# A change to a kernel

A Trainium2 kernel in Tile. Each change is traced through the code before it is run; then its result is given, and at the end why.

## The inputs

From the reference program:

~~~python
D_MODEL = 2048
BATCH = 1
SEQ = 256
DEPTH = 1
N_META = 16
N_BRANCH = 4
BRANCH_WIDTH = D_MODEL // 4
LRU_WIDTH = BRANCH_WIDTH
LRU_HEADS = 4
LRU_BLOCK = LRU_WIDTH // LRU_HEADS
LRU_CONV = 4
LRU_C = 8.0
POOL_WINDOWS = (2, 4, 8, 16)
POOL_WIDTH = BRANCH_WIDTH
POOL_GROUP = POOL_WIDTH // len(POOL_WINDOWS)
HGRN_HEADS = 4
HGRN_KDIM = 128
HGRN_VDIM = BRANCH_WIDTH // HGRN_HEADS
HGRN_KWIDTH = HGRN_HEADS * HGRN_KDIM
HGRN_VWIDTH = HGRN_HEADS * HGRN_VDIM
HGRN_CHUNK = 64
DIFF_HEADS = 4
DIFF_HEAD_DIM = 64
DIFF_VDIM = 2 * DIFF_HEAD_DIM
DIFF_QK_WIDTH = DIFF_HEADS * 2 * DIFF_HEAD_DIM
DIFF_V_WIDTH = DIFF_HEADS * DIFF_VDIM
ATTN_BLOCK = 128
REL_BUCKETS = 32
REL_MAX_DIST = 128
FFN_HIDDEN = ((8 * D_MODEL // 3 + 255) // 256) * 256
SPLIT_WIDTHS = (LRU_WIDTH, LRU_WIDTH, POOL_WIDTH, HGRN_KWIDTH, HGRN_KWIDTH, HGRN_VWIDTH, HGRN_VWIDTH, DIFF_QK_WIDTH, DIFF_QK_WIDTH, DIFF_V_WIDTH, N_BRANCH * D_MODEL)
N_IN = sum(SPLIT_WIDTHS)
_first_inputs = setup_inputs
~~~

The reference program's inputs, by name, type and shape:

~~~text
x: float32 [1, 256, 2048]
meta_tokens: float32 [16, 2048]
rel_bias: float32 [32, 4]
hgrn_lower_bounds: float32 [1, 512]
norm_mix_pre: float32 [1, 2048]
norm_mix_post: float32 [1, 2048]
norm_ffn_pre: float32 [1, 2048]
norm_ffn_post: float32 [1, 2048]
w_in: float32 [1, 2048, 13312]
lru_conv_w: float32 [1, 4, 512]
lru_conv_b: float32 [1, 512]
lru_w_a: float32 [1, 4, 128, 128]
lru_b_a: float32 [1, 512]
lru_w_x: float32 [1, 4, 128, 128]
lru_b_x: float32 [1, 512]
lru_lambda: float32 [1, 512]
pool_w: float32 [1, 4, 128, 128]
pool_scale: float32 [1, 512]
hgrn_norm: float32 [1, 128]
diff_lambda: float32 [1, 4, 64]
diff_subln: float32 [1, 128]
w_branch: float32 [1, 4, 512, 2048]
w_out: float32 [1, 2048, 2048]
ffn_w_gu: float32 [1, 2048, 11264]
ffn_w_down: float32 [1, 5632, 2048]
~~~

## The kernel

This version passes the check below.

~~~python
import math
from contextlib import ExitStack, contextmanager
import numpy as np
import concourse.bass as bass
import concourse.tile as tile
from concourse import mybir
from concourse._compat import with_exitstack
F32 = mybir.dt.float32
F32R = mybir.dt.float32r
U32 = mybir.dt.uint32
AF = mybir.ActivationFunctionType
ALU = mybir.AluOpType
AX = mybir.AxisListType
P = 128
D = 2048
KC = D // P
NM = 16
NS = 256
T = NM + NS
H = 4
FF = 5632
NB = FF // 512
EPS = 1e-6
LAMBDA_INIT = 0.8 - 0.6 * math.exp(-0.3 * 0)
NEG = -1.0e30
LEVELS = (64, 32, 16, 8, 4, 2, 1)
NR = 400
N_WARM = 10
RSTD_AT = 4
N_WARM2 = 10
LAG = 2
ZW = H * T
C_NMIX, C_NFFN, C_CW, C_CB, C_BA, C_BX, C_LAM, C_PSC, C_LB, C_HN, C_SUB = (
    0, 16, 32, 48, 52, 56, 60, 64, 68, 72, 73)
NPRM = 74
K_ID, K_REV, K_MASK = 0, 128, 256
NCST = 256 + 64 * len(LEVELS)
LRU_X, LRU_G, POOL_U, HQ, HF, HI, HOG, DQ, DK, DV = range(10)
class Weights:
    def __init__(self, nc, pools, units, pairs):
        self.nc, self.units = nc, units
        self.raw, self.spl = pools
        self.ahead = 4
        self.order = [(i, h) for i in range(len(units)) for h in range(2)]
        for i in pairs:
            self.order[2 * i:2 * i + 4] = [(i, 0), (i + 1, 0), (i, 1), (i + 1, 1)]
        self.at = {x: n for n, x in enumerate(self.order)}
        self.loaded, self.parts = {}, {}
        self.loaded_to = self.split_to = 0
    def load(self, upto):
        while self.loaded_to < min(upto, len(self.units)):
            i = self.loaded_to
            t = self.loaded[i] = self.raw.tile([P, 2048], F32, tag="raw", name=f"raw{i}")
            w = 512 if i == 2 else 2048
            for c in range(0, 2048, w):
                self.nc.sync.dma_start(out=t[:, c:c + w], in_=self.units[i][:, c:c + w])
            self.loaded_to += 1
    def steps(self):
        i, h = self.order[self.split_to]
        self.split_to += 1
        self.load(i + 1)
        n = 2 if i < 3 else 1
        w = 1024 // n
        hi = self.spl.tile([P, 1024], F32R, tag="wh", name=f"wh{i}_{h}")
        lo = self.spl.tile([P, 1024], F32R, tag="wl", name=f"wl{i}_{h}")
        self.parts[i, h] = hi, lo
        for q in range(n):
            s = slice(q * w, (q + 1) * w)
            r = self.loaded[i][:, h * 1024 + q * w: h * 1024 + (q + 1) * w]
            self.last_hi = self.nc.scalar.activation(hi[:, s], r, AF.Copy)
            e = self.nc.gpsimd if i == 0 else self.nc.vector
            self.last_lo = e.tensor_tensor(lo[:, s], r, hi[:, s].bitcast(F32), op=ALU.subtract)
            yield
    def split(self, upto):
        while self.split_to < min(upto, len(self.order)):
            for _ in self.steps():
                pass
    def get(self, i):
        self.load(i + 4)
        self.split(max(self.at[i, 0], self.at[i, 1]) + 1 + self.ahead)
        return self.parts.pop((i, 0)), self.parts.pop((i, 1))
@with_exitstack
def hybrid_block(ctx: ExitStack, tc: tile.TileContext, xT, xtok, prm, cst, lw, dlam, relb, onehot,
                 wpost, w_in, w_g, w_br, w_out, w_gu, w_dn, out):
    nc = tc.nc
    cp = ctx.enter_context(tc.tile_pool(name="cp", bufs=1))
    xp = ctx.enter_context(tc.tile_pool(name="xp", bufs=1))
    rawp = ctx.enter_context(tc.tile_pool(name="rawp", bufs=3))
    splp = ctx.enter_context(tc.tile_pool(name="splp", bufs=5))
    zp = ctx.enter_context(tc.tile_pool(name="zp", bufs=17))
    gp = ctx.enter_context(tc.tile_pool(name="gp", bufs=6))
    tp = ctx.enter_context(tc.tile_pool(name="tp", bufs=2))
    pm = ctx.enter_context(tc.tile_pool(name="pm", bufs=4, space=bass.MemoryType.PSUM))
    px = ctx.enter_context(tc.tile_pool(name="px", bufs=4, space=bass.MemoryType.PSUM))
    dp = ctx.enter_context(tc.tile_pool(name="dp", bufs=1, space=bass.MemoryType.DRAM))
    V, S, G, PE = nc.vector, nc.scalar, nc.gpsimd, nc.tensor
    def z(name, shape=(P, ZW), dtype=F32):
        return zp.tile(list(shape), dtype, tag="z", name=name)
    def g4(name, shape=(P, 1024), dtype=F32):
        return gp.tile(list(shape), dtype, tag="g", name=name)
    def t4(name, shape=(P, 1024), dtype=F32):
        return tp.tile(list(shape), dtype, tag="t", name=name)
    def mm(name, shape=(P, 512)):
        return pm.tile(list(shape), F32, tag="mm", name=name)
    def mx(name, shape=(P, 512)):
        return px.tile(list(shape), F32, tag="mx", name=name)
    def small(name, shape, dtype=F32):
        return cp.tile(list(shape), dtype, tag=name, name=name)
    units = [w_in[p * 4 + b] for p in (HF, HQ, HI, HOG, DQ, DK, DV, LRU_X, LRU_G, POOL_U) for b in range(4)]
    n_branch = len(units)
    STASH = 6
    gate_order = [(n, k) for n in range(4) for k in range(4)]
    sched = [("gate", x) for x in gate_order[:STASH]]
    for n in range(4):
        sched.append(("proj", n))
        sched += [("gate", x) for x in gate_order[STASH + 4 * n:STASH + 4 * n + 4]]
    for kind, x in sched:
        if kind == "gate":
            i = 4 * (4 * x[1] + x[0])
            units += [w_g[i + g] for g in range(4)]
        else:
            units += [w_br[4 * k + x] for k in range(4)]
    u_out = len(units)
    units += [w_out[i] for i in range(16)]
    u_gu = len(units)
    for j in range(NB):
        units += [w_gu[4 * i + g] for i in (j, NB + j) for g in range(4)]
    u_dn = len(units)
    units += [w_dn[i] for i in range(44)]
    W = Weights(nc, (rawp, splp), units, (0,))
    prm_t = small("prm", [P, NPRM])
    nc.sync.dma_start(out=prm_t, in_=prm)
    def col(c, n=1):
        return prm_t[:, c:c + n]
    ones = small("ones", [P, P])
    G.memset(ones, 1.0)
    c_mh = small("c_mh", [P, 1])
    G.memset(c_mh, -0.5)
    tbl = small("tbl", [P, 1])
    S.activation(tbl, ones[:, :1], AF.Sqrt)
    warm = mx("warm")
    for i in range(N_WARM):
        PE.matmul(warm[:, :P], lhsT=ones, rhs=ones, start=True, stop=True)
    def rsqrt(out_, var, shape):
        G.tensor_tensor(out_, var, c_mh.broadcast_to(list(shape)), op=ALU.pow)
    xs = xp.tile([P, 2, KC, T], F32R, tag="xs", name="xs")
    xh, xl = xs[:, 0], xs[:, 1]
    xr = []
    raw = [rawp.tile([P, 2048], F32, tag="raw", name=f"raw{i}") for i in range(2)]
    for i in range(4):
        t = z(f"xr{i}", (P, 4, T))
        w = 2 if i == 0 else 4
        for j in range(0, 4, w):
            nc.sync.dma_start(out=t[:, j:j + w, :], in_=xT[:, 4 * i + j:4 * i + j + w, :])
            if j == 0:
                for k in range(2):
                    nc.sync.dma_start(out=raw[k][:, 512 * i:512 * i + 512], in_=units[k][:, 512 * i:512 * i + 512])
        xr.append(t)
    for k in range(2):
        W.loaded[k] = raw[k]
    W.loaded_to = 2
    W.load(3)
    cst_t = small("cst", [P, NCST])
    nc.sync.dma_start(out=cst_t, in_=cst)
    ident = cst_t[:, K_ID:K_ID + P]
    rev = cst_t[:, K_REV:K_REV + P]
    first = [W.steps() for _ in range(4)]
    for kc in range(KC):
        if kc % 4 == 0:
            for g in first[kc // 8 * 2:kc // 8 * 2 + 2]:
                next(g)
        r = xr[kc // 4][:, kc % 4, :]
        x_act = S.activation(xh[:, kc, :], r, AF.Copy, scale=col(C_NMIX + kc))
        x_dve = V.scalar_tensor_tensor(xl[:, kc, :], r, col(C_NMIX + kc), xh[:, kc, :].bitcast(F32),
                                       op0=ALU.mult, op1=ALU.subtract)
    for g in first:
        for _ in g:
            pass
    W.split(5)
    x_done = x_act, x_dve, W.last_hi, W.last_lo
    rstd = small("rstd", [P, T])
    rhalf = small("rhalf", [P, 2])
    sq = [z(f"xsq{i}", (P, 4, T)) for i in range(4)]
    for i in range(2):
        G.tensor_tensor(sq[i], xr[i], xr[i], op=ALU.mult)
    def make_rstd():
        for i in range(2, 4):
            S.activation(sq[i], xr[i], AF.Square)
        yield
        V.tensor_tensor(sq[0], sq[0], sq[1], op=ALU.add)
        V.tensor_tensor(sq[2], sq[2], sq[3], op=ALU.add)
        yield
        V.tensor_tensor(sq[0], sq[0], sq[2], op=ALU.add)
        V.tensor_tensor(sq[0][:, 0:2, :], sq[0][:, 0:2, :], sq[0][:, 2:4, :], op=ALU.add)
        V.tensor_tensor(sq[0][:, 0, :], sq[0][:, 0, :], sq[0][:, 1, :], op=ALU.add)
        yield
        yield
        yield
        ps = mx("ps_ssq")
        PE.matmul(ps[:, :T], lhsT=ones, rhs=sq[0][:, 0, :], start=True, stop=True)
        for t in range(2):
            PE.matmul(ps[:, T + t:T + t + 1], lhsT=sq[0][:, 0, NM + t * P:NM + (t + 1) * P], rhs=ones[:, :1], start=True, stop=True)
        V.tensor_scalar(out=rstd, in0=ps[:, :T], scalar1=1.0 / D, scalar2=EPS, op0=ALU.mult, op1=ALU.add)
        r0, r1 = sq[1][:, 0, :], sq[1][:, 1, :]
        S.activation(r0, rstd, AF.Sqrt)
        V.reciprocal(r0, r0)
        V.tensor_tensor(r1, r0, r0, op=ALU.mult)
        V.scalar_tensor_tensor(r1, r1, -0.5, rstd, op0=ALU.mult, op1=ALU.mult)
        V.scalar_tensor_tensor(rstd, r1, 1.5, r0, op0=ALU.add, op1=ALU.mult)
        V.tensor_scalar(out=rhalf, in0=ps[:, T:T + 2], scalar1=1.0 / D, scalar2=EPS, op0=ALU.mult, op1=ALU.add)
        rsqrt(rhalf, rhalf, (P, 2))
        V.tensor_scalar_mul(rhalf, rhalf, 0.5)
    def passes(ps, hi, l, c, v, kc, n_kc=KC):
        a, b = hi[:, c * P:(c + 1) * P], l[:, c * P:(c + 1) * P]
        first, last = kc == 0, kc == n_kc - 1
        if len(ps.shape) == 2:
            PE.matmul(ps, lhsT=a, rhs=v[:, 0, :], start=first, stop=False)
            PE.matmul(ps, lhsT=a, rhs=v[:, 1, :], start=False, stop=False)
            PE.matmul(ps, lhsT=b, rhs=v[:, 0, :], start=False, stop=last)
        elif last:
            PE.matmul(ps[:, 1, :], lhsT=b, rhs=v[:, 0, :], start=False, stop=False)
            PE.matmul(ps, lhsT=a, rhs=v, start=False, stop=True)
        else:
            PE.matmul(ps, lhsT=a, rhs=v, start=first, stop=False)
            PE.matmul(ps[:, 1, :], lhsT=b, rhs=v[:, 0, :], start=False, stop=False)
    def blocks(us, ps_aps, ranges):
        parts = [W.get(u) for u in us]
        for h in range(2):
            for c in range(8):
                kc = 8 * h + c
                for pt, ps_ap, (lo, n) in zip(parts, ps_aps, ranges):
                    passes(ps_ap, *pt[h], c, xs[:, :, kc, lo:lo + n], kc)
            if h == 0:
                mixers.tick()
    def block(ps_ap, u, lo, n):
        blocks([u], [ps_ap], [(lo, n)])
    def two(t):
        return t.rearrange("p (a n) -> p a n", a=2)
    def split_to(hi, lo, src, scale=None):
        if scale is None:
            i = S.activation(hi, src, AF.Copy)
            V.tensor_tensor(lo, src, hi.bitcast(F32), op=ALU.subtract)
        else:
            i = S.activation(hi, src, AF.Copy, scale=scale)
            V.scalar_tensor_tensor(lo, src, scale, hi.bitcast(F32), op0=ALU.mult, op1=ALU.subtract)
        return i
    zt = {}
    yt = {}
    def alloc_y(k):
        yt[k] = [z(f"y{k}_{i}", (P, 2, 2, NS), F32R) for i in range(2)]
    def put_y(k, src, scale=None, tok=slice(None)):
        for i, y in enumerate(yt[k]):
            split_to(y[:, 0, :, tok], y[:, 1, :, tok], src[:, 2 * i:2 * i + 2, :], scale)
    def R4(t):
        return t.rearrange("p (h t) -> p h t", h=H)
    def mixer_c():
        yield 1
        lbt = small("lbt", [P, 28])
        e0, lb, la_, l1b, omb = (lbt[:, 4 * i:4 * i + 4] for i in range(5))
        V.tensor_tensor(e0, col(C_LB, 4), col(C_LB, 4), op=ALU.subtract)
        S.activation(e0, e0, AF.Exp)
        yield
        V.reciprocal(lb, e0)
        V.tensor_tensor(lb, lb, e0, op=ALU.mult)
        V.tensor_tensor(lb, lb, lb, op=ALU.subtract)
        t5 = lbt[:, 20:24]
        V.tensor_scalar(out=t5, in0=lb, scalar1=0.0, scalar2=NEG, op0=ALU.is_equal, op1=ALU.mult)
        V.tensor_scalar_max(la_, lb, 1e-37)
        V.tensor_scalar(out=omb, in0=lb, scalar1=-1.0, scalar2=1.0, op0=ALU.mult, op1=ALU.add)
        yield 4
        f = zt[HF]
        m = z("c_m", (P, H, T))
        V.scalar_tensor_tensor(m, f, -1.0, f, op0=ALU.mult, op1=ALU.max)
        yield
        S.activation(m, m, AF.Exp, scale=-1.0)
        S.activation(m, m, AF.Ln, bias=1.0)
        S.activation(la_, la_, AF.Ln)
        S.activation(l1b, omb, AF.Ln)
        yield
        yield
        ls = z("c_ls", (P, H, T))
        V.tensor_tensor(la_, la_, t5, op=ALU.add)
        V.scalar_tensor_tensor(ls, f, 0.0, m, op0=ALU.min, op1=ALU.subtract)
        yield
        def bc(v):
            return v.unsqueeze(2).broadcast_to([P, H, T])
        k, dd = f, m
        V.tensor_tensor(k, ls, f, op=ALU.subtract)
        G.tensor_tensor(ls, ls, bc(l1b), op=ALU.add)
        yield
        S.activation(k, k, AF.Exp)
        G.tensor_tensor(dd, ls, bc(la_), op=ALU.subtract)
        yield
        V.scalar_tensor_tensor(dd, dd, -1.0, dd, op0=ALU.mult, op1=ALU.max)
        G.tensor_tensor(k, k, bc(omb), op=ALU.mult)
        yield
        S.activation(dd, dd, AF.Exp, scale=-1.0)
        V.tensor_tensor(ls, ls, bc(la_), op=ALU.max)
        S.activation(dd, dd, AF.Ln, bias=1.0)
        msk = z("c_msk", (P, H, T))
        G.memset(msk, 1.0)
        for t0 in (0, NM, NM + P):
            G.memset(msk[:, :, t0:t0 + 1], 0.0)
        yield
        yield
        V.tensor_tensor(ls, ls, dd, op=ALU.add)
        yield
        b = z("c_b", (P, H, T))
        flat = lambda t: t.rearrange("p h t -> p (h t)")
        V.tensor_tensor_scan(flat(b), flat(msk), flat(ls), 0.0, op0=ALU.mult, op1=ALU.add)
        yield 8
        q = zt[HQ]
        kR, bR, kA, bA = k[:, :, NM:], b[:, :, NM:], k[:, :, :NM], b[:, :, :NM]
        acc = z("c_acc", (P, 8, P))
        psd = [mx(f"psd{i}", (P, 4, P)) for i in range(2)]
        for i in range(8):
            h, c = i // 2, i % 2
            PE.matmul(psd[i // 4][:, i % 4, :], lhsT=kR[:, h, c * P:(c + 1) * P],
                      rhs=q[:, h, c * P:(c + 1) * P], start=True, stop=True)
        def halves(t, w):
            v = t.rearrange("p h (n a w) -> p h n a w", a=2, w=w)
            return v[:, :, :, 0, :], v[:, :, :, 1, :]
        def level_exp(w):
            e = z(f"c_e{w}", (P, H, NS))
            el, er = halves(e, w)
            bl, br = halves(bR, w)
            ref = bl[:, :, :, w - 1:w].broadcast_to([P, H, P // w, w])
            V.tensor_tensor(el, ref, bl, op=ALU.subtract)
            V.tensor_tensor(er, br, ref, op=ALU.subtract)
            S.activation(e, e, AF.Exp)
            return e
        def level_mul(e, w):
            el, er = halves(e, w)
            V.tensor_tensor(el, el, halves(kR, w)[0], op=ALU.mult)
            V.tensor_tensor(er, er, halves(q, w)[1], op=ALU.mult)
        def level_mm(e, w):
            ps = mx(f"psl{w}", (P, 8, 64 // w, w))
            e8 = e.rearrange("p h (c t) -> p (h c) t", c=2)
            for i in range(8):
                PE.matmul(ps[:, i], lhsT=e8[:, i, :], rhs=e8[:, i, :].rearrange("p (n a w) -> p n a w", a=2, w=w)[:, :, 1, :],
                          start=True, stop=True)
            return ps
        def level_put(ps, li, w):
            mk = cst_t[:, K_MASK + 64 * li:K_MASK + 64 * li + 64].bitcast(U32)
            mk = mk.rearrange("p (n w) -> p n w", w=w).unsqueeze(1).broadcast_to([P, 8, 64 // w, w])
            V.copy_predicated(acc.rearrange("p i (n a w) -> p i n a w", a=2, w=w)[:, :, :, 1, :], mk, ps)
        es, pss = {}, {}
        n = len(LEVELS)
        for i in range(n + 3):
            if i == 1:
                for j in range(2):
                    V.tensor_tensor(acc[:, 4 * j:4 * j + 4, :], psd[j], ident.unsqueeze(1).broadcast_to([P, 4, P]), op=ALU.mult)
            if 3 <= i:
                level_put(pss.pop(i - 3), i - 3, LEVELS[i - 3])
            if 2 <= i < n + 2:
                pss[i - 2] = level_mm(es.pop(i - 2), LEVELS[i - 2])
            yield
            if 1 <= i < n + 1:
                level_mul(es[i - 1], LEVELS[i - 1])
            if i < n:
                yield
                es[i] = level_exp(LEVELS[i])
            yield
        qe = z("c_qe", (P, H, NS))
        S.activation(qe, bR, AF.Exp)
        kb = z("c_kb", (P, 768))
        ke, ka, ka2 = R4(kb[:, :512]), R4(kb[:, 512:576]), R4(kb[:, 576:640])
        eb = kb[:, 640:644]
        bl4 = bR[:, :, P - 1:P]
        V.tensor_tensor(ke, bl4.broadcast_to([P, H, P]), bR[:, :, :P], op=ALU.subtract)
        V.tensor_tensor(ka, bA[:, :, NM - 1:NM].broadcast_to([P, H, NM]), bA, op=ALU.subtract)
        V.tensor_copy(eb.unsqueeze(2), bl4)
        yield
        G.tensor_tensor(qe, qe, q, op=ALU.mult)
        S.activation(kb[:, :576], kb[:, :576], AF.Exp)
        S.activation(eb, eb, AF.Exp)
        yield
        V.tensor_tensor(ke, ke, kR[:, :, :P], op=ALU.mult)
        G.tensor_tensor(ka, ka, kA, op=ALU.mult)
        G.tensor_tensor(ka2, ka, eb.unsqueeze(2).broadcast_to([P, H, NM]), op=ALU.mult)
        yield
        yield
        xa = z("c_xa", (P, 1024))
        psa = [mx(f"psa{i}", (NM, 2, NS)) for i in range(2)]
        for h in range(H):
            PE.matmul(psa[h // 2][:, h % 2, :P], lhsT=ka[:, h, :], rhs=qe[:, h, :P], start=True, stop=True)
            PE.matmul(psa[h // 2][:, h % 2, P:], lhsT=ka2[:, h, :], rhs=qe[:, h, P:], start=True, stop=True)
        yield
        for i in range(2):
            V.tensor_copy(xa[:NM, 512 * i:512 * i + 512], psa[i].rearrange("p h t -> p (h t)"))
        xa4 = R4(xa[:NM])
        xb = z("c_xb", (P, 1024))
        psb = mx("psb", (P, H, P))
        for h in range(H):
            PE.matmul(psb[:, h, :], lhsT=ke[:, h, :], rhs=qe[:, h, P:], start=True, stop=True)
        yield
        V.tensor_copy(xb[:, :512], psb.rearrange("p h t -> p (h t)"))
        xb4 = R4(xb[:, :512])
        yield 12
        v = zt[HI]
        pv = mx("pvA", (NM, H, P))
        for h in range(H):
            PE.transpose(out=pv[:, h, :], in_=v[:, h, :NM], identity=ident)
        yield
        V.tensor_copy(xb[:NM, 512:1024], pv.rearrange("p h t -> p (h t)"))
        va = R4(xb[:NM, 512:1024])
        vt = z("c_vt", (P, 2, H, P))
        for c in range(2):
            pv = mx(f"pv{c}", (P, H, P))
            for h in range(H):
                PE.transpose(out=pv[:, h, :], in_=v[:, h, NM + c * P:NM + (c + 1) * P], identity=ident)
            yield
            V.tensor_copy(vt[:, c], pv)
        yield
        on = z("c_on", (P, 2, H, P))
        st = small("c_st", [P, 16])
        po = []
        for c in range(2):
            ps = mx(f"po{c}", (P, H, P))
            for h in range(H):
                PE.matmul(ps[:, h, :], lhsT=acc[:, 2 * h + c, :], rhs=vt[:, c, h, :], start=True, stop=False)
                if c:
                    PE.matmul(ps[:, h, :], lhsT=xb4[:, h, :], rhs=vt[:, 0, h, :], start=False, stop=False)
                PE.matmul(ps[:, h, :], lhsT=xa4[:, h, c * P:(c + 1) * P], rhs=va[:, h, :], start=False, stop=True)
            yield
            S.activation(on[:, c], ps, AF.Square)
            po.append(ps)
        yield
        V.tensor_reduce(out=st[:, 0:8], in_=on.rearrange("p c h v -> p (c h) v"), axis=AX.X, op=ALU.add)
        V.tensor_scalar(out=st[:, 8:16], in0=st[:, 0:8], scalar1=1.0 / P, scalar2=EPS, op0=ALU.mult, op1=ALU.add)
        rsqrt(st[:, 8:16], st[:, 8:16], (P, 8))
        yield
        for c in range(2):
            V.tensor_tensor(on[:, c], po[c], st[:, 8 + 4 * c:12 + 4 * c].unsqueeze(2).broadcast_to([P, H, P]), op=ALU.mult)
        yield 16
        og = zt[HOG]
        th = z("c_th", (P, H, NS))
        S.activation(th, og, AF.Tanh, scale=0.5)
        hw = small("hw", [P, 1])
        V.tensor_scalar_mul(hw, col(C_HN), 0.5)
        yield
        V.scalar_tensor_tensor(th, th, 1.0, og, op0=ALU.add, op1=ALU.mult)
        for c in range(2):
            pt = mx(f"pt{c}", (P, H, P))
            for h in range(H):
                PE.transpose(out=pt[:, h, :], in_=on[:, c, h, :], identity=ident)
            yield
            sl = th[:, :, c * P:(c + 1) * P]
            V.scalar_tensor_tensor(sl, pt, hw, sl, op0=ALU.mult, op1=ALU.mult)
        yield
        alloc_y(2)
        put_y(2, th)
        yield
    lamt = small("lamt", [P, 4])
    def mixer_d():
        yield 12
        rb = small("rb", [32, H])
        nc.gpsimd.dma_start(out=rb, in_=relb)
        oh = z("d_oh", (32, T))
        nc.gpsimd.dma_start(out=oh, in_=onehot)
        dl = z("d_dl", (P, 256))
        nc.gpsimd.dma_start(out=dl, in_=bass.AP(tensor=dlam.tensor, offset=dlam.offset, ap=[[0, P], [1, 256]]))
        rr = z("d_rr", (H, NR))
        G.memset(rr, NEG)
        yield 16
        pr = mx("d_pr")
        PE.matmul(pr[:H, :T], lhsT=rb, rhs=oh, start=True, stop=True)
        d4 = dl.rearrange("p (i d) -> p i d", i=4)
        V.tensor_tensor(d4[:, 0, :], d4[:, 0, :], d4[:, 1, :], op=ALU.mult)
        V.tensor_tensor(d4[:, 1, :], d4[:, 2, :], d4[:, 3, :], op=ALU.mult)
        V.tensor_reduce(out=lamt[:, 0:2], in_=d4[:, 0:2, :], axis=AX.X, op=ALU.add)
        yield
        V.tensor_copy(rr[:, :T], pr[:H, :T])
        rd = dp.tile([H, NR], F32, tag="rd", name="rd")
        nc.gpsimd.dma_start(out=rd, in_=rr)
        S.activation(lamt[:, 0:2], lamt[:, 0:2], AF.Exp)
        yield
        V.tensor_tensor(lamt[:, 2:3], lamt[:, 1:2], lamt[:, 0:1], op=ALU.subtract)
        V.tensor_scalar_add(lamt[:, 2:3], lamt[:, 2:3], -LAMBDA_INIT)
        bias = []
        for c, (off, n) in enumerate(((128, NM + P), (0, T))):
            bt = z(f"d_bias{c}", (P, H, n))
            nc.gpsimd.dma_start(out=bt, in_=bass.AP(tensor=rd.tensor, offset=rd.offset + off, ap=[[1, P], [NR, H], [1, n]]))
            bias.append(bt)
        yield 24
        q, k = zt[DQ], zt[DK]
        st = small("d_st", [P, 48])
        od = z("d_on", (P, 2, H, P))
        vt = None
        lgs = {}
        def logits(c, n):
            lg = lgs[c] = [z(f"d_lg{c}{i}", (P, H, n)) for i in range(2)]
            todo = []
            for h in range(H):
                for m in range(2):
                    ps = mx(f"d_ps{c}{h}{m}")
                    pr_ = slice(64 * m, 64 * m + 64)
                    PE.matmul(ps[:, :n], lhsT=q[pr_, h, c * P:(c + 1) * P], rhs=k[pr_, h, :n], start=True, stop=True)
                    todo.append((m, h, ps))
                yield
                for m, h_, ps in todo:
                    V.tensor_tensor_reduce(out=lg[m][:, h_, :], in0=ps[:, :n], in1=bias[c][:, h_, :], scale=1.0, scalar=-3e38,
                                           op0=ALU.add, op1=ALU.max, accum_out=st[:, 4 * m + h_:4 * m + h_ + 1])
                todo = []
            V.tensor_scalar_mul(st[:, 8:16], st[:, 0:8], -1.0)
            yield
            for m in range(2):
                for h in range(H):
                    i = 4 * m + h
                    S.activation(lg[m][:, h, :], lg[m][:, h, :], AF.Exp, bias=st[:, 8 + i:9 + i],
                                 accum_out=st[:, 16 + i:17 + i])
                yield
            V.reciprocal(st[:, 24:32], st[:, 16:24])
            V.tensor_scalar(out=st[:, 28:32], in0=st[:, 28:32], scalar1=lamt[:, 2:3], scalar2=None, op0=ALU.mult)
            r0 = st[:, 24:28].unsqueeze(2).broadcast_to([P, H, n])
            G.tensor_tensor(lg[0], lg[0], r0, op=ALU.mult)
            yield
            for h in range(H):
                V.scalar_tensor_tensor(lg[0][:, h, :], lg[1][:, h, :], st[:, 28 + h:29 + h], lg[0][:, h, :],
                                       op0=ALU.mult, op1=ALU.add)
            yield
        for c, n in enumerate((NM + P, T)):
            yield from logits(c, n)
            if vt is None:
                yield 28
                v = zt[DV]
                va = z("d_va", (NM, H, P))
                pv = mx("d_pvA", (NM, H, P))
                for h in range(H):
                    PE.transpose(out=pv[:, h, :], in_=v[:, h, :NM], identity=ident)
                yield
                V.tensor_copy(va, pv)
                vt = z("d_vt", (P, 2, H, P))
                for cc in range(2):
                    pv = mx(f"d_pv{cc}", (P, H, P))
                    for h in range(H):
                        PE.transpose(out=pv[:, h, :], in_=v[:, h, NM + cc * P:NM + (cc + 1) * P], identity=ident)
                    yield
                    V.tensor_copy(vt[:, cc], pv)
            lg = lgs.pop(c)
            wt = z(f"d_wt{c}", (P, c + 1, H, P))
            wa = z(f"d_wa{c}", (NM, H, P))
            pw = mx(f"d_pwA{c}", (NM, H, P))
            for h in range(H):
                PE.transpose(out=pw[:, h, :], in_=lg[0][:, h, :NM], identity=rev)
            yield
            V.tensor_copy(wa, pw)
            for cc in range(c + 1):
                pw = mx(f"d_pw{c}{cc}", (P, H, P))
                for h in range(H):
                    PE.transpose(out=pw[:, h, :], in_=lg[0][:, h, NM + cc * P:NM + (cc + 1) * P], identity=rev)
                yield
                V.tensor_copy(wt[:, cc], pw)
            yield
            ps = mx(f"d_po{c}", (P, H, P))
            for h in range(H):
                PE.matmul(ps[:, h, :], lhsT=wa[:, h, :], rhs=va[:, h, :], start=True, stop=False)
                for cc in range(c + 1):
                    PE.matmul(ps[:, h, :], lhsT=wt[:, cc, h, :], rhs=vt[:, cc, h, :], start=False, stop=cc == c)
            yield
            S.activation(od[:, c], ps, AF.Square)
            yield
            V.tensor_reduce(out=st[:, 32 + 4 * c:36 + 4 * c], in_=od[:, c], axis=AX.X, op=ALU.add)
            rs = st[:, 40 + 4 * c:44 + 4 * c]
            V.tensor_scalar(out=rs, in0=st[:, 32 + 4 * c:36 + 4 * c], scalar1=1.0 / P, scalar2=EPS, op0=ALU.mult, op1=ALU.add)
            rsqrt(rs, rs, (P, 4))
            yield
            V.tensor_tensor(od[:, c], ps, rs.unsqueeze(2).broadcast_to([P, H, P]), op=ALU.mult)
            yield
        alloc_y(3)
        sw = small("sw", [P, 1])
        V.tensor_scalar_mul(sw, col(C_SUB), 1.0 - LAMBDA_INIT)
        for c in range(2):
            pt = mx(f"d_pt{c}", (P, H, P))
            for h in range(H):
                PE.transpose(out=pt[:, h, :], in_=od[:, c, h, :], identity=ident)
            yield
            sl = slice(c * P, (c + 1) * P)
            put_y(3, pt, sw, sl)
    def mixer_a():
        yield 24
        a = small("a_sp", [P, 32])
        e, s, s2, po, sp, m8, p8, hb = (a[:, 4 * i:4 * i + 4] for i in range(8))
        lam = col(C_LAM, 4)
        V.scalar_tensor_tensor(e, lam, -1.0, lam, op0=ALU.mult, op1=ALU.max)
        V.tensor_scalar_min(e, e, 87.0)
        yield
        S.activation(e, e, AF.Exp, scale=-1.0)
        yield
        V.tensor_scalar_add(s, e, 2.0)
        V.reciprocal(s, s)
        V.tensor_tensor(s, s, e, op=ALU.mult)
        V.tensor_tensor(s2, s, s, op=ALU.mult)
        V.tensor_scalar(out=po, in0=s2, scalar1=2.0 / 17, scalar2=2.0 / 15, op0=ALU.mult, op1=ALU.add)
        for c in (13, 11, 9, 7, 5, 3, 1):
            V.tensor_tensor(po, po, s2, op=ALU.mult)
            V.tensor_scalar_add(po, po, 2.0 / c)
        V.tensor_tensor(po, po, s, op=ALU.mult)
        V.tensor_scalar(out=sp, in0=lam, scalar1=-1.0, scalar2=0.0, op0=ALU.mult, op1=ALU.max)
        V.tensor_tensor(sp, sp, po, op=ALU.add)
        V.tensor_scalar_mul(m8, sp, -8.0)
        V.tensor_scalar_mul(p8, sp, 8.0)
        V.tensor_scalar_mul(hb, col(C_BX, 4), 0.5)
        yield 32
        u = zt[LRU_X]
        xc = z("a_xc", (P, H, T))
        for b in range(4):
            cw = [col(C_CW + 4 * b + j) for j in range(4)]
            V.tensor_scalar(out=xc[:, b, :], in0=u[:, b, :], scalar1=cw[3], scalar2=col(C_CB + b), op0=ALU.mult, op1=ALU.add)
            for j in (2, 1, 0):
                sh = 3 - j
                V.scalar_tensor_tensor(xc[:, b, sh:], u[:, b, :T - sh], cw[j], xc[:, b, sh:], op0=ALU.mult, op1=ALU.add)
            yield
        r = z("a_r", (P, H, T))
        ti = z("a_i", (P, H, T))
        for b in range(4):
            ps = mx(f"a_pr{b}")
            PE.matmul(ps[:, :T], lhsT=lwt(b), rhs=xc[:, b, :], start=True, stop=True)
            ps2 = mx(f"a_pi{b}")
            PE.matmul(ps2[:, :T], lhsT=lwt(4 + b), rhs=xc[:, b, :], start=True, stop=True)
            yield
            V.tensor_scalar(out=r[:, b, :], in0=ps[:, :T], scalar1=col(C_BA + b), scalar2=-80.0, op0=ALU.add, op1=ALU.max)
            S.activation(ti[:, b, :], ps2[:, :T], AF.Tanh, bias=hb[:, b:b + 1], scale=0.5)
        yield
        S.activation(r, r, AF.Exp, scale=-1.0)
        V.scalar_tensor_tensor(ti, ti, 1.0, xc, op0=ALU.add, op1=ALU.mult)
        yield
        V.tensor_scalar_add(r, r, 1.0)
        for b in range(4):
            V.reciprocal(r[:, b, :], r[:, b, :])
            yield
        th, aa = xc, z("a_a", (P, H, T))
        for b in range(4):
            S.activation(aa[:, b, :], r[:, b, :], AF.Exp, scale=m8[:, b:b + 1])
        yield
        for b in range(4):
            S.activation(th[:, b, :], r[:, b, :], AF.Tanh, scale=p8[:, b:b + 1])
        a2 = r
        G.tensor_tensor(a2, aa, aa, op=ALU.mult)
        yield
        yield
        V.scalar_tensor_tensor(a2, a2, 1.0, th, op0=ALU.add, op1=ALU.mult)
        V.tensor_scalar_max(a2, a2, 1e-37)
        yield
        f2 = lambda t: t.rearrange("p h t -> p (h t)")
        S.activation(a2, a2, AF.Sqrt)
        G.memset(aa[:, :, 0:1], 0.0)
        yield
        yield
        V.scalar_tensor_tensor(ti, a2, 0.5, ti, op0=ALU.mult, op1=ALU.mult)
        hh = a2
        V.tensor_tensor_scan(f2(hh), f2(aa), f2(ti), 0.0, op0=ALU.mult, op1=ALU.add)
        yield 36
        g = zt[LRU_G]
        w = z("a_w", (P, H, NS))
        G.tensor_tensor(w, g, g, op=ALU.mult)
        yield
        V.tensor_scalar(out=w, in0=w, scalar1=0.044715, scalar2=1.0, op0=ALU.mult, op1=ALU.add)
        V.tensor_tensor(w, w, g, op=ALU.mult)
        yield
        S.activation(w, w, AF.Tanh, scale=math.sqrt(2.0 / math.pi))
        yield
        V.scalar_tensor_tensor(w, w, 1.0, g, op0=ALU.add, op1=ALU.mult)
        V.tensor_tensor(w, w, hh[:, :, NM:], op=ALU.mult)
        yield
        alloc_y(0)
        put_y(0, w, 0.5)
    def mixer_b():
        yield 40
        u = zt[POOL_U]
        s = z("b_s", (P, H, T))
        s2 = z("b_s2", (P, H, T))
        pl = z("b_p", (P, H, NS))
        G.tensor_tensor(s[:, :, 1:], u[:, :, 1:], u[:, :, :T - 1], op=ALU.add)
        yield
        G.tensor_tensor(s2[:, 1:, 3:], s[:, 1:, 3:], s[:, 1:, 1:T - 2], op=ALU.add)
        V.scalar_tensor_tensor(pl[:, 0, :], s[:, 0, NM:], 1.0 / 2, u[:, 0, NM:], op0=ALU.mult, op1=ALU.subtract)
        yield
        G.tensor_tensor(s[:, 2:, 7:], s2[:, 2:, 7:], s2[:, 2:, 3:T - 4], op=ALU.add)
        V.scalar_tensor_tensor(pl[:, 1, :], s2[:, 1, NM:], 1.0 / 4, u[:, 1, NM:], op0=ALU.mult, op1=ALU.subtract)
        yield
        G.tensor_tensor(s2[:, 3, 15:], s[:, 3, 15:], s[:, 3, 7:T - 8], op=ALU.add)
        V.scalar_tensor_tensor(pl[:, 2, :], s[:, 2, NM:], 1.0 / 8, u[:, 2, NM:], op0=ALU.mult, op1=ALU.subtract)
        yield
        V.scalar_tensor_tensor(pl[:, 3, :], s2[:, 3, NM:], 1.0 / 16, u[:, 3, NM:], op0=ALU.mult, op1=ALU.subtract)
        alloc_y(1)
        for i in range(0, 4, 2):
            yield
            pss = []
            for j in (i, i + 1):
                ps = mx(f"b_ps{j}")
                PE.matmul(ps[:, :NS], lhsT=lwt(8 + j), rhs=pl[:, j, :], start=True, stop=True)
                pss.append(ps)
            yield
            for j, ps in zip((i, i + 1), pss):
                y = yt[1][j // 2]
                split_to(y[:, 0, j % 2, :], y[:, 1, j % 2, :], ps[:, :NS], col(C_PSC + j))
    @contextmanager
    def behind(*instructions):
        with ExitStack() as es:
            for i in instructions:
                es.enter_context(tc.issue_after(i.ins))
            yield
    class Mixers:
        def __init__(self):
            self.gens = [[g, 0] for g in (mixer_c(), mixer_d(), mixer_a(), mixer_b())]
            self.done = 0
        def tick(self, width=2):
            with behind(*x_done):
                next(rs, None)
            n = 0
            for e in list(self.gens):
                if e[1] <= self.done:
                    try:
                        with behind(*x_done):
                            e[1] = next(e[0]) or 0
                    except StopIteration:
                        self.gens.remove(e)
                    n += 1
                    if n == width:
                        return
    rs = make_rstd()
    mixers = Mixers()
    lwz = None
    def lwt(k):
        return lwz[k // 6][:, k % 6, :]
    def evacuate(p, b, ps, lo, n):
        if n == T:
            V.tensor_tensor(zt[p][:, b, :], ps[:, :n], rstd[:, lo:lo + n], op=ALU.mult)
            return
        o, r = zt[p][:, b, :], rstd[:, lo:lo + n]
        ps = two(ps)
        if p == DQ:
            o = o.rearrange("p (c t) -> p c t", c=2)[:, :, ::-1]
            r = r.rearrange("p (c t) -> p c t", c=2)
            hi, lo = (ps[:, k, :].rearrange("p (c t) -> p c t", c=2) for k in range(2))
        else:
            hi, lo = ps[:, 0, :], ps[:, 1, :]
        S.activation(o, lo, AF.Copy)
        V.tensor_tensor(o, hi, o, op=ALU.add)
        V.scalar_tensor_tensor(o, o, 0.125 if p == DQ else 1.0, r, op0=ALU.mult, op1=ALU.mult)
    held = []
    for i in range(n_branch):
        p, b = (HF, HQ, HI, HOG, DQ, DK, DV, LRU_X, LRU_G, POOL_U)[i // 4], i % 4
        real = p in (HQ, HOG, DQ, LRU_G)
        lo, n = (NM, NS) if real else (0, T)
        if b == 0:
            zt[p] = z(f"z{p}", (P, H, n))
        if i == 0:
            pair = [mm(f"ps_b{k}") for k in range(2)]
            blocks([0, 1], [t[:, :T] for t in pair], [(0, T)] * 2)
        elif i >= 2:
            ps = mx(f"ps_b{i}") if i < RSTD_AT else mm(f"ps_b{i}")
            block(two(ps) if real else ps[:, :n], i, lo, n)
        if i < 2:
            ps = pair[i]
        if i < RSTD_AT:
            held.append((p, b, ps, lo, n))
        else:
            evacuate(p, b, ps, lo, n)
        if i == RSTD_AT - 1:
            for h in held:
                evacuate(*h)
        if i == 26:
            lwz = [z(f"lw{j}", (P, 6, P)) for j in range(2)]
            for j in range(2):
                nc.gpsimd.dma_start(out=lwz[j], in_=lw[:, 6 * j:6 * j + 6, :])
        mixers.done = i + 1
        mixers.tick()
    gates = {}
    mgh, mgl = [None] * 4, [None] * 4
    u = n_branch
    def xstat(ps, u0, n_units, lhs, apart=0, tick=None):
        apart = min(apart, n_units)
        steps = [(g, h, t) for g in range(n_units - apart) for h in range(2) for t in range(2)]
        steps += [(g, h, t) for t in range(2) for g in range(n_units - apart, n_units) for h in range(2)]
        got = {}
        for g, h, t in steps:
            if g not in got:
                got[g] = W.get(u0 + g)
            for c in range(2):
                kc = 4 * g + 2 * h + c
                product(ps[t], *lhs(kc, t), got[g][h], c, kc == 0, kc == 4 * n_units - 1)
            if tick and t:
                tick()
    def product(ps, a, b, parts, c, first, last):
        wh, wl = (w[:, c * 512:(c + 1) * 512] for w in parts)
        PE.matmul(ps, lhsT=a, rhs=wh, start=first, stop=False)
        PE.matmul(ps, lhsT=b, rhs=wh, start=False, stop=False)
        PE.matmul(ps, lhsT=a, rhs=wl, start=False, stop=last)
    def tok(t):
        return slice(t * P, (t + 1) * P)
    def to_channels(name, src, hi, lo, scale=None):
        for i in range(2):
            pt = mx(f"{name}{i}", (P, 2, NS))
            for c in range(2):
                for t in range(2):
                    o = (2 * i + c) * P
                    PE.transpose(out=pt[:, c, tok(t)], in_=src[:, t, o:o + P], identity=ident)
            split_to(hi[:, 2 * i:2 * i + 2, :], lo[:, 2 * i:2 * i + 2, :], pt, scale)
    def do_gate(n, k, u):
        gt = gates[n, k] = g4(f"gt{n}{k}", (P, 2, 512))
        ps = [mm(f"ps_g{n}{k}{t}") for t in range(2)]
        xstat(ps, u, 4, lambda kc, t: (xs[:, 0, kc, NM + t * P:NM + (t + 1) * P], xs[:, 1, kc, NM + t * P:NM + (t + 1) * P]),
              tick=mixers.tick)
        for t in range(2):
            S.activation(gt[:, t, :], ps[t], AF.Tanh, scale=rhalf[:, t:t + 1])
        return u + 4
    def do_proj(n, u):
        gts = [gates.pop((n, k)) for k in range(4)]
        for k in range(4):
            ps = [(mm, mx)[k % 2](f"ps_p{n}{k}{t}") for t in range(2)]
            y = yt[k]
            xstat(ps, u + k, 1, lambda kc, t: (y[kc // 2][:, 0, kc % 2, tok(t)], y[kc // 2][:, 1, kc % 2, tok(t)]))
            for t in range(2):
                V.scalar_tensor_tensor(gts[k][:, t, :], gts[k][:, t, :], 1.0, ps[t], op0=ALU.add, op1=ALU.mult)
            if k % 2:
                G.tensor_tensor(gts[k - 1], gts[k - 1], gts[k], op=ALU.add)
        G.tensor_tensor(gts[0], gts[0], gts[2], op=ALU.add)
        mgh[n] = z(f"mgh{n}", (P, 4, NS), F32R)
        mgl[n] = z(f"mgl{n}", (P, 4, NS), F32R)
        return u + 4, lambda: to_channels(f"pt_m{n}", gts[0], mgh[n], mgl[n], 0.5)
    turns = []
    for kind, x in sched:
        while kind == "proj" and mixers.gens:
            mixers.tick()
        if kind == "gate":
            u = do_gate(*x, u)
            while turns:
                turns.pop()()
        else:
            u, turn_m = do_proj(x, u)
            turns.append(turn_m)
    assert u == u_out
    wb = [z(f"wb{i}", (P, 1024)) for i in range(2)]
    for i in range(2):
        nc.gpsimd.dma_start(out=wb[i], in_=bass.AP(tensor=wpost.tensor, offset=wpost.offset + 1024 * i, ap=[[0, P], [1, 1024]]))
    xt = []
    for i in range(4):
        t = z(f"xt{i}", (P, 1024))
        nc.gpsimd.dma_start(out=t, in_=xtok[:, i // 2, (i % 2) * 1024:(i % 2 + 1) * 1024])
        xt.append(t)
    st = small("st", [P, 32])
    def mean_eps(dst, src):
        V.tensor_reduce(out=dst, in_=src, axis=AX.X, op=ALU.add)
        V.tensor_scalar(out=dst, in0=dst, scalar1=1.0 / D, scalar2=EPS, op0=ALU.mult, op1=ALU.add)
    def last_root(dst, src, base):
        V.tensor_scalar(out=dst, in0=src, scalar1=1.0 / D, scalar2=base, op0=ALU.mult, op1=ALU.add)
        rsqrt(dst, dst, (P, 1))
    def c1(i):
        return st[:, i:i + 1]
    hd = dp.tile([2, P, D], F32, tag="hd", name="hd")
    def weigh(n, t):
        hs = h1[2 * t + n // 2][:, (n % 2) * 512:(n % 2 + 1) * 512]
        V.tensor_tensor(hs, ps[t], wb[n // 2][:, (n % 2) * 512:(n % 2 + 1) * 512], op=ALU.mult)
    def last_turn():
        while turns:
            turns.pop()()
    for n in range(4):
        ps = [mm(f"ps_o{n}{t}") for t in range(2)]
        if n == 3:
            W.ahead = 3
        xstat(ps, u_out + 4 * n, 4, lambda kc, t: (mgh[kc // 4][:, kc % 4, tok(t)], mgl[kc // 4][:, kc % 4, tok(t)]), 1,
              last_turn)
        if n == 0:
            h1 = [z(f"h1_{j}", (P, 1024)) for j in range(4)]
        if n < 3:
            for t in range(2):
                jk = t4(f"jk{n}{t}", (P, 512))
                S.activation(jk, ps[t], AF.Square, accum_out=c1(4 * t + n))
                weigh(n, t)
                if n == 2:
                    mean_eps(c1(24 + t), st[:, 4 * t:4 * t + 3])
    def residual(t, lo, n):
        i, s = 2 * t + lo // 1024, slice(lo % 1024, lo % 1024 + n)
        return V.scalar_tensor_tensor(h1[i][:, s], h1[i][:, s], c1(8 + t), xt[i][:, s], op0=ALU.mult, op1=ALU.add)
    def residual2(t, lo, n):
        i, s = 2 * t + lo // 1024, slice(lo % 1024, lo % 1024 + n)
        S.activation(h1[i][:, s], h1[i][:, s], AF.Copy, scale=c1(8 + t))
        G.tensor_tensor(h1[i][:, s], h1[i][:, s], xt[i][:, s], op=ALU.add)
    h2 = xp.tile([P, 2, KC, NS], F32R, tag="xs", name="h2")
    h2h, h2l = h2[:, 0], h2[:, 1]
    def h2_at(kc, t):
        return h2h[:, kc, tok(t)], h2l[:, kc, tok(t)]
    def keep_warm(name, n):
        ps = mx(name)
        for i in range(n):
            PE.matmul(ps[:, :P], lhsT=ones, rhs=ones, start=True, stop=True)
    def turn(k0):
        pt = mx(f"pt_h{k0}", (P, 2, NS))
        for t in range(2):
            if k0 == 0 and t == 1:
                keep_warm("warm2", N_WARM2)
            for c in range(2):
                o = ((k0 + c) % 8) * P
                PE.transpose(out=pt[:, c, t * P:(t + 1) * P], in_=h1[2 * t + k0 // 8][:, o:o + P], identity=ident)
        return pt
    first_ps = [mm(f"ps_f0g{t}") for t in range(2)]
    with tc.manual_schedule(engines={mybir.EngineType.DVE, mybir.EngineType.Activation, mybir.EngineType.PE}):
        for t in range(2):
            jk = t4(f"jk3{t}", (P, 512))
            S.activation(jk, ps[t], AF.Square, accum_out=c1(4 * t + 3))
            last_root(c1(8 + t), c1(4 * t + 3), c1(24 + t))
            residual(t, 0, 256)
            if t == 0:
                residual(0, 256, 256)
                residual(0, 512, 512)
        later = {0: [lambda: residual(1, 256, 256), lambda: residual(1, 512, 512)],
                 1: [lambda: residual2(0, 1024, 512), lambda: residual2(1, 1024, 512), lambda: weigh(3, 0)],
                 2: [lambda: weigh(3, 1)],
                 3: [lambda: residual2(0, 1536, 512), lambda: residual2(1, 1536, 512)]}
        for p in range(8 + LAG):
            if p < 8:
                pt = turn(2 * p)
                for c in range(2):
                    last = S.activation(h2h[:, 2 * p + c, :], pt[:, c, :], AF.Copy, scale=col(C_NFFN + 2 * p + c))
                for f in later.get(p, ()):
                    f()
                if 2 <= p < 7:
                    W.split(W.split_to + 1)
                for c in range(2):
                    kc = 2 * p + c
                    V.scalar_tensor_tensor(h2l[:, kc, :], pt[:, c, :], col(C_NFFN + kc), h2h[:, kc, :].bitcast(F32),
                                           op0=ALU.mult, op1=ALU.subtract)
            if p >= LAG:
                for kc in (2 * (p - LAG), 2 * (p - LAG) + 1):
                    for t in range(2):
                        product(first_ps[t], *h2_at(kc, t), W.parts[u_gu + kc // 4, kc // 2 % 2], kc % 2, kc == 0, kc == KC - 1)
    W.ahead = 4
    for t in range(2):
        for j in range(2):
            i = 2 * t + j
            nc.gpsimd.dma_start(out=hd[t, :, 1024 * j:1024 * j + 1024], in_=h1[i])
    def ffn_root():
        for t in range(2):
            for j in range(4):
                i, s = 2 * t + j // 2, slice(j % 2 * 512, j % 2 * 512 + 512)
                S.activation(xt[i][:, s], h1[i][:, s], AF.Square, accum_out=c1(4 * t + j))
            mean_eps(c1(10 + t), st[:, 4 * t:4 * t + 4])
        rsqrt(st[:, 10:12], st[:, 10:12], (P, 2))
    hid_h, hid_l = [], []
    def gate_part(j, ps):
        ft = t4(f"ft{j}", (P, 2, 512))
        for t in range(2):
            S.activation(ft[:, t, :], ps[t], AF.Silu, scale=c1(10 + t))
        return ft
    def swiglu(j, ft, ps):
        for t in range(2):
            V.scalar_tensor_tensor(ft[:, t, :], ps[t], c1(10 + t), ft[:, t, :], op0=ALU.mult, op1=ALU.mult)
        for k, lst in ((2 * j, hid_h), (2 * j + 1, hid_l)):
            lst.append((z if k < 17 else g4)(f"hid{k}", (P, 4, NS), F32R))
        return lambda: to_channels(f"pt_f{j}", ft, hid_h[j], hid_l[j])
    with behind(last):
        ffn_root()
    for j in range(NB):
        if j == 0:
            for g in range(4):
                for h in range(2):
                    del W.parts[u_gu + g, h]
            ps = first_ps
        else:
            ps = [mm(f"ps_f{j}g{t}") for t in range(2)]
            xstat(ps, u_gu + 8 * j, 4, h2_at, tick=last_turn)
        ft = gate_part(j, ps)
        ps = [mm(f"ps_f{j}u{t}") for t in range(2)]
        xstat(ps, u_gu + 8 * j + 4, 4, h2_at)
        turns.append(swiglu(j, ft, ps))
    yb = xp.tile([P, 4, D], F32, tag="xs", name="yb")
    y2, hb_ = yb[:, 0:2], yb[:, 2:4]
    nc.gpsimd.dma_start(out=hb_, in_=hd.rearrange("t p d -> p t d"))
    for n in range(4):
        wt = t4(f"wf{n}", (P, 1024))
        nc.gpsimd.dma_start(out=wt[:, :512], in_=bass.AP(tensor=wpost.tensor, offset=wpost.offset + D + 512 * n, ap=[[0, P], [1, 512]]))
        ps = [mm(f"ps_d{n}{t}") for t in range(2)]
        xstat(ps, u_dn + 11 * n, 11, lambda kc, t: (hid_h[kc // 4][:, kc % 4, tok(t)], hid_l[kc // 4][:, kc % 4, tok(t)]),
              2 if n == 3 else 1, last_turn)
        for t in range(2):
            S.activation(wt[:, 512:], ps[t], AF.Square, scale=c1(10 + t), accum_out=c1(16 + 4 * t + n))
            if n == 3:
                last_root(c1(28 + t), c1(16 + 4 * t + n), c1(26 + t))
            V.scalar_tensor_tensor(y2[:, t, 512 * n:512 * n + 512], ps[t], c1(10 + t), wt[:, :512], op0=ALU.mult, op1=ALU.mult)
            if n == 2:
                mean_eps(c1(26 + t), st[:, 16 + 4 * t:19 + 4 * t])
            if n == 3:
                for j in range(4):
                    s = slice(512 * j, 512 * j + 512)
                    if t == 1 and j == 3:
                        S.activation(y2[:, t, s], y2[:, t, s], AF.Copy, scale=c1(28 + t))
                        G.tensor_tensor(y2[:, t, s], y2[:, t, s], hb_[:, t, s], op=ALU.add)
                    else:
                        V.scalar_tensor_tensor(y2[:, t, s], y2[:, t, s], c1(28 + t), hb_[:, t, s], op0=ALU.mult, op1=ALU.add)
                    nc.sync.dma_start(out=out[t, :, s], in_=y2[:, t, s])
def _bucket():
    n = np.arange(T)
    nf = np.maximum(n, 1).astype(np.float32)
    large = 16 + (np.log(nf / np.float32(16)) / np.float32(math.log(8.0)) * np.float32(16)).astype(np.int32)
    return np.where(n < 16, n, np.minimum(large, 31))
def _constants():
    c = np.zeros((P, NCST), np.float32)
    c[:, K_ID:K_ID + P] = np.eye(P, dtype=np.float32)
    c[:, K_REV:K_REV + P] = np.eye(P, dtype=np.float32)[::-1]
    s = np.arange(P)
    for i, w in enumerate(LEVELS):
        j = np.arange(64)
        tt = (j // w) * 2 * w + w + j % w
        ok = (s[:, None] // (2 * w) == tt[None, :] // (2 * w)) & (s[:, None] // w % 2 == 0)
        c[:, K_MASK + 64 * i:K_MASK + 64 * (i + 1)] = ok
    oh = np.zeros((32, T), np.float32)
    oh[_bucket()[::-1], np.arange(T)] = 1.0
    return c, oh
def _host(a):
    f = np.ascontiguousarray
    x, meta = a["x"][0], a["meta_tokens"]
    xa = np.concatenate([meta, x], 0)
    prm = np.zeros((P, NPRM), np.float32)
    def put(c, v):
        v = v.reshape(-1, P).T
        prm[:, c:c + v.shape[1]] = v
    put(C_NMIX, a["norm_mix_pre"][0])
    put(C_NFFN, a["norm_ffn_pre"][0])
    prm[:, C_CW:C_CW + 16] = a["lru_conv_w"][0].reshape(4, 4, P).transpose(2, 1, 0).reshape(P, 16)
    put(C_CB, a["lru_conv_b"][0])
    put(C_BA, a["lru_b_a"][0])
    put(C_BX, a["lru_b_x"][0])
    put(C_LAM, a["lru_lambda"][0])
    put(C_PSC, a["pool_scale"][0])
    put(C_LB, a["hgrn_lower_bounds"][0])
    put(C_HN, a["hgrn_norm"][0])
    put(C_SUB, a["diff_subln"][0])
    cst, oh = _constants()
    lw = np.concatenate([a["lru_w_a"][0], a["lru_w_x"][0], a["pool_w"][0]], 0).transpose(1, 0, 2)
    def stationary(w):
        return f(w.reshape(KC, P, -1, P).transpose(2, 1, 0, 3)).reshape(-1, P, 2048)
    def moving(w):
        k = w.shape[0]
        return f(w.reshape(k // 512, 4, P, -1, 512).transpose(3, 0, 2, 1, 4)).reshape(-1, P, 2048)
    w_in = a["w_in"][0]
    return {
        "xT": f(xa.T.reshape(KC, P, T).transpose(1, 0, 2)),
        "xtok": f(x.reshape(2, P, D).transpose(1, 0, 2)),
        "prm": prm, "cst": cst, "lw": f(lw), "dlam": f(a["diff_lambda"][0].reshape(1, 256)),
        "relb": f(a["rel_bias"]), "onehot": oh,
        "wpost": f(np.stack([a["norm_mix_post"][0], a["norm_ffn_post"][0]])),
        "w_in": stationary(w_in[:, :40 * P]), "w_g": moving(w_in[:, 40 * P:]),
        "w_br": np.concatenate([moving(w) for w in a["w_branch"][0]], 0), "w_out": moving(a["w_out"][0]),
        "w_gu": moving(a["ffn_w_gu"][0]), "w_dn": moving(a["ffn_w_down"][0]),
    }
def kernel(**inputs):
    import concourse.bacc as _bacc
    from concourse.bass_utils import run_bass_kernel_spmd as _run
    arrays = _host({k: np.asarray(v) for k, v in inputs.items()})
    nc = _bacc.Bacc("TRN2", target_bir_lowering=False, num_devices=1)
    args, named = [], {}
    for name, a in arrays.items():
        named[f"in_{name}"] = a
        args.append(nc.dram_tensor(f"in_{name}", a.shape, mybir.dt.from_np(a.dtype), kind="ExternalInput").ap())
    o = nc.dram_tensor("out_0", (2, P, D), F32, kind="ExternalOutput").ap()
    with tile.TileContext(nc, schedule_with_timeline_sim=True) as tc:
        hybrid_block(tc, *args, o)
    r = _run(nc, [named], core_ids=[0])
    return r.results[0]["out_0"].reshape(1, NS, D)
~~~

## The check

Each version is built for the chip and then run in the instruction-level simulator with its race detector on. The run must end, and the outputs must be finite and agree with the reference within bounds. A version can fail by a data race, a semaphore race, a deadlock, NaN or inf, wrong values, a read of memory that it has not written, or a refusal by the build. The simulator fills memory that was never written with NaN and refuses most reads of bytes that still belong to an earlier tile. Tile gives a tile its slot at its first write; tiles of one tag take their slots in the order in which the code first writes them, while other ready work may be reordered; a deadlock over slots is found when the kernel is built.

## Change 1, to the kernel above

~~~diff
--- before.py
+++ after.py
@@ -68,8 +68,7 @@
             s = slice(q * w, (q + 1) * w)
             r = self.loaded[i][:, h * 1024 + q * w: h * 1024 + (q + 1) * w]
             self.last_hi = self.nc.scalar.activation(hi[:, s], r, AF.Copy)
-            e = self.nc.gpsimd if i == 0 else self.nc.vector
-            self.last_lo = e.tensor_tensor(lo[:, s], r, hi[:, s].bitcast(F32), op=ALU.subtract)
+            self.last_lo = self.nc.vector.tensor_tensor(lo[:, s], r, hi[:, s].bitcast(F32), op=ALU.subtract)
             yield
     def split(self, upto):
         while self.split_to < min(upto, len(self.order)):
@@ -181,12 +180,11 @@
     rstd = small("rstd", [P, T])
     rhalf = small("rhalf", [P, 2])
     sq = [z(f"xsq{i}", (P, 4, T)) for i in range(4)]
-    for i in range(2):
-        G.tensor_tensor(sq[i], xr[i], xr[i], op=ALU.mult)
     def make_rstd():
-        for i in range(2, 4):
+        for i in range(4):
             S.activation(sq[i], xr[i], AF.Square)
-        yield
+            if i % 2:
+                yield
         V.tensor_tensor(sq[0], sq[0], sq[1], op=ALU.add)
         V.tensor_tensor(sq[2], sq[2], sq[3], op=ALU.add)
         yield
~~~

### Trace

1. The diff, hunk by hunk.
- Hunk 1, `Weights.steps`: the `lo` subtract for unit `i == 0` moves from GpSimd to VectorE. It touches `raw0` (tag "raw"), `wh0_h` and `wl0_h` (tags "wh", "wl", 5 slots each), and the handle `last_lo` that enters `x_done`.
- Hunk 2: two GpSimd squares into `sq[0]`, `sq[1]` are removed. `make_rstd` now squares all four `xr[i]` on ScalarE and yields after i=1 and i=3. It touches tag "z" (17 slots) and the tick count of `rs`.

2. Is the hunk 1 operand set legal? `lo[:, s]` is a float32r SBUF output, `r` is float32 SBUF, and `hi[:, s].bitcast(F32)` is SBUF. All three start at partition 0. For i=0, `n = 2` and `w = 512`, so each operand is [128, 512], the form units 1 and 2 give VectorE. `hi[:, s]` is written by the activation one line above, and Tile orders that read. `r` covers columns `h*1024 + q*512`, written by the four `raw[k][:, 512*i:512*i+512]` DMAs. Every read has a writer.

3. Does `x_done` change? `self.order` begins (0,0), (1,0), (0,1), (1,1), (2,0). The four `first` generators take the first four, and `W.split(5)` takes (2,0). So `W.last_lo` is unit 2's VectorE subtract both before and after. The `behind(*x_done)` edges stay as they were.

4. The new first step that writes, inside `behind(*x_done)`. The squares of `sq[0]`, `sq[1]` now follow `x_act` and `last_hi` on ScalarE. They read `xr[0]`, `xr[1]`, loaded at the start. Neither `x_act` nor `last_hi` reads `sq`, so these edges form no cycle. The removed GpSimd block carried only waits on the `xr` DMAs, and the new squares receive the same waits from Tile.

5. Yields in `make_rstd`. Before: 1 after the squares, 1 after the first adds, 3 after the folds, 5 in all, so the tail that writes `rstd` ran on the 6th `next(rs, None)`. After: 2 + 1 + 3 = 6 yields, so the tail runs on the 7th call.

6. Ticks in the branch loop; each `tick` calls `next(rs, None)` once.
- i=0: `blocks([0, 1], ...)` ticks at `h == 0` (tick 1), and the loop end ticks (tick 2).
- i=1: neither `i == 0` nor `i >= 2` holds, so no block runs; the loop end gives tick 3.
- i=2: tick 4 in the block, tick 5 at the end.
- i=3: tick 6 in the block. Then `if i == RSTD_AT - 1: for h in held: evacuate(*h)` runs. Tick 7 follows `mixers.done = i + 1`.
The old tail landed on tick 6, just ahead of the evacuation, which matches `RSTD_AT = 4`. No tick was spare.

7. The new generator against those ticks.
- Tick 1: squares 0, 1.
- Tick 2: squares 2, 3.
- Tick 3: `sq[0]+sq[1]`, `sq[2]+sq[3]`.
- Tick 4: the three folds.
- Ticks 5 and 6: bare `yield`s.
- Tick 7: `ps = mx("ps_ssq")`, then `V.tensor_scalar(out=rstd, in0=ps[:, :T], ...)`.

8. Who writes `rstd` before its first read? The four held entries are p=HF, b=0..3, with `real` false, so n = T = 272. Each executes `V.tensor_tensor(zt[p][:, b, :], ps[:, :n], rstd[:, lo:lo + n], op=ALU.mult)` between tick 6 and tick 7. `rstd = small("rstd", [P, T])` only declares the tile. Its only writers sit in the tail, traced at tick 7. Tile draws dependencies from trace order, so these four reads have no earlier writer, and the tick 7 write counts as a later overwrite. All 128 × 272 elements are read unwritten.

9. How does that surface? `rstd` has its own tag in `cp` with one buffer, and a tile takes its slot at its first write, which here comes after the reads. The builder's handling of a tile read before any write is not among the printed lines. If the run proceeds, the first faulty access is the b=0 read of unwritten bytes. NaN from there would fill `zt[HF]` and pass through `mixer_c`, `yt[2]` and the projections to `out`.

10. Remaining places. `rhalf` is written at tick 7 and, outside the tail, first read in `do_gate`, far later. From i=4 on, `evacuate` finds `rstd` written. For tag "z" through tick 7: 4 `xr`, 4 `sq`, `z4`, `c_m` make at most 10 of 17. For tag "mx": `ps_ssq` now follows the evacuation of `ps_b2` and `ps_b3`, within 4 slots. `mixer_c` waits at `yield 4` until tick 7 and reads `zt[HF]` after its writes.

11. Weighing. Hunk 1 closes. Hunk 2 delays the `rstd` write by one tick, past four reads, on every schedule. The read of never-written `rstd` comes first and the NaN is its consequence. A refusal at build is possible but rests on unprinted builder behaviour. The forecast is failure by a read of unwritten memory.

Verdict before the run: it reads memory that it has not written, or goes out of bounds (chance of passing: 2 in 100).

### Result

The version read memory that it had not written, or went out of bounds.

~~~text
RuntimeError: Attempt to read data for sbuf tensor rstd_192 (id: 29) accessed memory that's uninitialized
~~~

## Trying a fix

Step 8 found this fault: `rstd_192` is the tile `rstd`, whose first writer comes at tick 7, after four held evacuations. The extra yield from the squares set it off. A repair must restore five yields; dropping one bare yield before `ps_ssq` keeps both square pairs on separate ticks.

~~~diff
--- before.py
+++ after.py
@@ -192,5 +192,4 @@
         V.tensor_tensor(sq[0][:, 0:2, :], sq[0][:, 0:2, :], sq[0][:, 2:4, :], op=ALU.add)
         V.tensor_tensor(sq[0][:, 0, :], sq[0][:, 0, :], sq[0][:, 1, :], op=ALU.add)
-        yield
         yield
         yield
~~~

The yields become 2 + 1 + 2, so the tail is traced on tick 6, inside block 3 and before the held evacuations read `rstd`. The tag "mx" again sees `warm`, `ps_b2`, `ps_b3` and `ps_ssq` in its 4 slots, as in the passing kernel. Tag "z" holds at most 10 of 17 through tick 7. The remaining risk is a changed schedule around the ScalarE squares or the unit 0 subtracts on VectorE; neither adds a cyclic wait, so a pass is expected. Chance of passing: 93 in 100.

The patched version passed the check.

The run confirms that a tail traced on tick 6 writes `rstd` before the held evacuations read it; the patched version was not run on a chip. The patch cures the fault by trace order, with no added wait. It gives up one of the three bare yields, one tick of distance between the folds and the `ps_ssq` matmuls. The sentence that a repair must restore five yields was too strict: any count up to five traces the tail by tick 6, before the held evacuations. The VectorE subtract and the ScalarE squares passed only together, so neither is proven alone.

## Why change 1 failed

The rule that decides the case comes from the code and from how Tile works: each `tick` advances `make_rstd` by one `next(rs, None)`, and Tile draws dependencies from the order in which accesses are traced. Before the change the generator's 5 yields protected the unchanged `evacuate` lines.

The code settles that a chip would be harmed too (not run): `zt[HF]` would be scaled by stale SBUF bytes instead of the norm factor.

The trace in hindsight. The forecast was right, and by the real cause. Steps 5 to 8 decided it, and they hold. Step 9 rested on builder lines that are not printed; the result settles that doubt, since the build accepted a tile read before its first write and the simulator stopped at the read. The NaN path through `mixer_c` to `out` in step 9 was not run. The trace named no second fault, and the patched version passed without showing one.

To carry over. When a change adds or removes a `yield` in a generator that is stepped by a shared tick, recount the ticks up to each fixed point in the main loop that reads the generator's results, and confirm that the write is still traced before the first read.
